# A change to a kernel

A Trainium2 kernel in raw Bass. Each change is traced through the code before it is run; then its result is given, and at the end why.

## The inputs

From the reference program:

~~~python
D_MODEL = 1024
BATCH = 1
SEQ = 256
DEPTH = 1
HEAD_DIM = 64
SB_HEADS = (D_MODEL // 2) // HEAD_DIM
DIFF_HEADS = (D_MODEL // 2) // (2 * HEAD_DIM)
SB_WIDTH = SB_HEADS * HEAD_DIM
DIFF_WIDTH = DIFF_HEADS * 2 * HEAD_DIM
MIX_WIDTH = SB_WIDTH + DIFF_WIDTH
IN_WIDTH = 3 * MIX_WIDTH
D_FF = -(-8 * D_MODEL // (3 * 256)) * 256
Q_BLOCK = 128
ROPE_THETA = 10000.0
NORM_EPS = 1e-6
SUBLN_EPS = 1e-5
DEPTH_2 = 2
N_Q_HEADS = 8
N_KV_HEADS = 2
Q_PER_KV = N_Q_HEADS // N_KV_HEADS
WINDOW = 128
ATTN_BLOCK = 128
ATTN_Q_WIDTH = N_Q_HEADS * HEAD_DIM
ATTN_KV_WIDTH = N_KV_HEADS * HEAD_DIM
N_RET_HEADS = 8
RET_KEY_DIM = 32
RET_VAL_DIM = 64
RET_CHUNK = 128
RET_QK_WIDTH = N_RET_HEADS * RET_KEY_DIM
RET_V_WIDTH = N_RET_HEADS * RET_VAL_DIM
D_FF_DENSE = 2816
N_EXPERTS = 8
TOP_K = 2
D_FF_EXPERT = 1408
N_DENSE_LAYERS = (DEPTH_2 + 1) // 2
N_MOE_LAYERS = DEPTH_2 // 2
IN_WIDTH_2 = sum(IN_SIZES)
DEEPNORM_ALPHA = (2 * DEPTH_2) ** 0.25
DEEPNORM_BETA = (8 * DEPTH_2) ** -0.25
def setup_inputs(seed=0):
    out = dict(first_inputs(seed))
    for name, value in second_inputs(seed + 1).items():
        if name != "x":
            out[name + "_2"] = value
    return out
def setup_inputs(seed=0):
    import zlib
    import numpy as np
    out = dict(_drawn_inputs(seed))
    spreads = {}
    factors = {'diff_q_norm_g': 4.317,
     'diff_k_norm_g': 5.42,
     'lambda_q1': 55.884,
     'lambda_k2': 2.822,
     'diff_subln_g': 4.792,
     'ffn_norm_g': 4.291,
     'ln_emb_g_2': 2.692,
     'ln_emb_b_2': 2.697,
     'b_gate_2': 52.355,
     'sink_logits_2': 61.75,
     'decay_fwd_2': 21.896,
     'decay_bwd_2': 22.016,
     'w_o_attn_2': 2.729,
     'router_b_2': 52.558}
    for name, (base, spread) in spreads.items():
        noise = np.random.default_rng([zlib.crc32(name.encode()), seed]).standard_normal(out[name].shape)
        drawn = base * np.exp(spread * noise) if base else spread * noise
        out[name] = jnp.asarray(drawn.astype(out[name].dtype))
    for name, factor in factors.items():
        out[name] = (out[name] * factor).astype(out[name].dtype)
    return out
~~~

## The kernel

This version passes the check below. Parts that the changes do not touch are left out, as marked.

~~~python
import math
from contextlib import ExitStack
import numpy as np
import concourse.bass as bass
from concourse import mybir
F32 = mybir.dt.float32
F32R = mybir.dt.float32r
U32 = mybir.dt.uint32
ALU = mybir.AluOpType
ACT = mybir.ActivationFunctionType
AX = mybir.AxisListType
P = 128
T = 256
TT = T // P
D = 1024
KT = D // P
# ... lines 17 to 26 left out
LOOP = PAIRS_DENSE - TAIL
# ... lines 28 to 45 left out
RAW_MOE = 2 * RING
# ... lines 47 to 110 left out
def two_blocks(nc, A, const_dram, out):
    with ExitStack() as ctx:
        def sb(name, shape, dt=F32):
            return ctx.enter_context(nc.sbuf_tensor(name, shape, dt))
        def sem(name):
            return ctx.enter_context(nc.semaphore(name))
# ... lines 117 to 124 stand in the diff
        h_lo_t = sb("h_lo_t", [P, 2, T], F32R)
        zeros = sb("zeros", [P, 512], F32R)
        x = sb("x", [P, TT, D])
        gb = sb("gb", [P, 2, D])
        const = sb("const", list(CONST_TABLE.shape))
        small = sb("small", [P, 768])
        scr_at = nc.sbuf_base + (-nc.sbuf_base) % 32
        scr = sb("scr", [P, 16896])
        ps = ctx.enter_context(nc.psum_tensor("ps", [P, 8, 512], F32))
# ... lines 134 to 154 left out
        normed = area(14848, TT, D)
        d_a, d_e = [s_a, area(3072, 4, 384)], [s_b, area(14848, 4, 384)]
        silu_t, hid = area(4096, 2, T), area(4608, 2, T)
# ... lines 158 to 161 left out
        flat = lambda v: v[:, :, :].rearrange("p k t -> p (k t)")
        wd_hi = [None, flat(mt_hi), over("wd_hi2", scr_at, 6144, UNIT)[:, :], over("wd_hi3", scr_at, 10240, UNIT)[:, :]]
        wd_lo = [None, flat(mt_lo), over("wd_lo2", scr_at, 8192, UNIT)[:, :], over("wd_lo3", scr_at, 12288, UNIT)[:, :]]
        wo_hi, wo_lo = over("wo_hi", scr_at, 5888, UNIT)[:, :], over("wo_lo", scr_at, 7936, UNIT)[:, :]
        raw_moe = [raw[:, (U_MOE + k) % RING, :] for k in range(RING)] + [area(at, UNIT) for at in (0, 2048, 4096)]
        wh_moe = [w_hi[:, (U_MOE + k) % RING, :] for k in range(RING)] + [flat(mt_hi)]
        wl_moe = [w_lo[:, (U_MOE + k) % RING, :] for k in range(RING)] + [flat(mt_lo)]
        xg_hi = [over("xg_hi0", scr_at, 6144, 1024), over("xg_hi1", scr_at, 7168, 1024)]
        xg_lo = [over("xg_lo0", scr_at, 8192, 1024), over("xg_lo1", scr_at, 9216, 1024)]
        h_hi_m = over("h_hi_m", scr_at, 10240, FT * P)
        h_lo_m = over("h_lo_m", scr_at, 10240 + FT * P, FT * P)
        y_hi = over("y_hi", scr_at, 10240 + 2 * FT * P, 1024)
        y_lo = over("y_lo", scr_at, 11264 + 2 * FT * P, 1024)
# ... lines 175 to 181 stand in the diff
        spill_told = area(16384, TT, SPILLS, 2)
        spill_of = area(16400, TT, 3, SPILLS, EXPERTS)
        spill_qty = area(16544, TT, 3, SPILLS)
        spill_in = area(16576, TT, 3, EXPERTS)
        spill_on = area(16640, SPILLS, EXPERTS)
        spill_tmp = area(16664, 3, EXPERTS)
# ... lines 188 to 200 left out
        y_mix = area(9984, 2, TT, D)
        merged = area(0, TT, D)
# ... lines 203 to 226 left out
        slot_of = sb("slot_of", [P, 2 * PASSES])[:, :].rearrange("p (e c) -> p e c", c=2)
        spill = sb("spill", [P, 2 * SPILLS], mybir.dt.int32)
        idx_u = sb("idx_u", [P, TT, 8], U32)
        slot_token = sb("slot_token", [P, PASSES], U32)
        x_dram = nc.dram_tensor("x_dram", (T, D), F32, kind="Internal").ap()
        rw_hi = sb("rw_hi", [P, KT * 8], F32R)
        rw_lo = sb("rw_lo", [P, KT * 8], F32R)
        rw_raw = sb("rw_raw", [P, KT * 8])
        rb = tiny(184, 8)
        logit_t = sb("logit_t", [EXPERTS, T])
        spare = tiny(764, 1)
        raw_landed = [sem(f"raw_landed{i}") for i in range(RING)]
        raw_moe_landed = [raw_landed[(U_MOE + k) % RING] for k in range(RING)] + [sem(f"raw_moe_landed{i}") for i in range(RING)]
        hi_ready, lo_ready, unit_used = sem("hi_ready"), sem("lo_ready"), sem("unit_used")
# ... lines 241 to 246 stand in the diff
        x_turned, xg_hi_ready, xg_ready = sem("x_turned"), sem("xg_hi_ready"), sem("xg_ready")
        y_hi_ready, y_ready, pick_ready = sem("y_hi_ready"), sem("y_ready"), sem("pick_ready")
        act_step, dve_step, pool_step = sem("act_step"), sem("dve_step"), sem("pool_step")
        x_landed = [sem(f"x_landed{t}") for t in range(TT)]
        consts_landed, small1_landed = sem("consts_landed"), sem("small1_landed")
        gb_landed, gb_used = sem("gb_landed"), sem("gb_used")
        var_ready, rstd_ready = sem("var_ready"), sem("rstd_ready")
        rows_ready, rows_turned, xt_hi_ready, xt_ready = sem("rows_ready"), sem("rows_turned"), sem("xt_hi_ready"), sem("xt_ready")
        zeroed = sem("zeroed")
        stored = sem("stored")
        S = {}
        def ev(name):
            if name not in S:
                S[name] = sem(name)
            return S[name]
        block = ctx.enter_context(nc.Block())
        class Chain:
            def __init__(self, engine, step):
                self.engine, self.step, self.n = engine, step, 0
            def __call__(self, ins):
                self.n += 1
                ins.then_inc(self.step, 1)
                self.engine.wait_ge(self.step, self.n)
        def wait_evacuated(eng, q):
# ... lines 271 to 276 stand in the diff
        def _(sp):
            sp.dma_start(x[:, 0, :], A["x"][0, 0:P, :]).then_inc(x_landed[0], 16)
            sp.dma_start(ident, const_dram[:, 0:P]).then_inc(ev("ident_landed"), 16)
            sp.dma_start(x[:, 1, :], A["x"][0, P:T, :]).then_inc(x_landed[1], 16)
            first = k_major(A["w_in"][0])[:, :, IN1[0][1]:IN1[0][1] + 256]
            whole = raw[:, 0, :].rearrange("p (k n) -> p k n", k=KT)
# ... lines 283 to 289 left out
            def fill(place, landed, first, second, width):
                for half, src in ((0, first), (1, second)):
                    dst = place[:, half * width:(half + 1) * width]
                    if len(src.shape) == 3:
                        dst = dst.rearrange("p (k n) -> p k n", k=src.shape[1])
                    elif len(src.shape) == 4:
                        dst = dst.rearrange("p (e k n) -> p e k n", e=src.shape[1], k=src.shape[2])
                    sp.dma_start(dst, src).then_inc(landed, 16)
# ... lines 298 to 329 left out
            def load_moe(m, e):
# ... lines 331 to 345 left out
                dst = raw_moe[m % RAW_MOE][:, 0:rows * width].rearrange("p (k n) -> p k n", n=width)
                sp.dma_start(dst[:, 0:2], v[:, 0:2]).then_inc(raw_moe_landed[m % RAW_MOE], 16)
                sp.dma_start(dst[:, 2:], v[:, 2:]).then_inc(raw_moe_landed[m % RAW_MOE], 16)
# ... lines 349 to 372 left out
        def _(pool):
# ... lines 374 to 379 left out
            def load_norm(n):
                if n:
                    pool.wait_ge(gb_used, n)
                for i, v in enumerate(norms[n]):
                    if v is not None:
                        pool.dma_start(gb[:, i, :], row(v, D)).then_inc(gb_landed, 16)
# ... lines 386 to 389 left out
            pool.wait_ge(unit_used, 2)
# ... lines 391 to 470 left out
        def _(act):
            link = Chain(act, act_step)
            A_ = nc.scalar.activation
            def split_hi(u, slot, count):
                act.wait_ge(raw_landed[slot], count * 32)
                if not (isinstance(u, int) and u < RING):
                    act.wait_ge(unit_used, u - RING + 1)
                A_(w_hi[:, slot, :], raw[:, slot, :], ACT.Copy).then_inc(hi_ready, 1)
            def split_to(u, dst, used):
                act.wait_ge(raw_landed[u % RING], (u // RING + 1) * 32)
                act.wait_ge(unit_used, used)
                A_(dst, raw[:, u % RING, :], ACT.Copy).then_inc(hi_ready, 1)
# ... lines 483 to 485 left out
            def evac(u, q, dst, src, func=ACT.Copy):
                act.wait_ge(unit_used, u + 1)
                A_(dst, src, func).then_inc(evacuated[q % 2], 1)
            def fetch_table(func):
                A_(spare, table("ones")[:, 0:1], func)
            def take_turned(n, t, half):
                act.wait_ge(rows_turned, 4 * n + 2 * t + half + 1)
                A_(xt_hi[:, 4 * half:4 * half + 4, t * P:(t + 1) * P],
                   ps[:, 2 + 2 * t + half, :].rearrange("p (k s) -> p k s", k=4), ACT.Copy).then_inc(xt_hi_ready, 1)
# ... lines 495 to 505 left out
            def first_norm():
# ... lines 507 to 511 left out
                A_(w_hi[:, 0, 0:1024], raw[:, 0, 0:1024], ACT.Copy).then_inc(ev("first_hi"), 1)
# ... lines 513 to 517 left out
                A_(w_hi[:, 0, 1024:2048], raw[:, 0, 1024:2048], ACT.Copy).then_inc(hi_ready, 1)
                take_turned(0, 1, 0)
                take_turned(0, 1, 1)
            def root(n, src, dst):
                act.wait_ge(ev("group_var"), n + 1)
                A_(dst, src, ACT.Sqrt).then_inc(ev("group_root"), 1)
# ... lines 524 to 526 left out
            def unit1(n):
# ... lines 528 to 531 left out
                dst = {"q": qT[:, 2 * second:2 * second + 2, :], "k": kT[:, 2 * second:2 * second + 2, :],
# ... lines 533 to 548 left out
            def sb_pv(g):
                act.wait_ge(ev("sb_pv"), g + 1)
                A_(mt_hi[:, 2 * g:2 * g + 2, :], ps[:, 6 + g, :].rearrange("p (k t) -> p k t", k=2), ACT.Copy).then_inc(ev("sb_mt_hi"), 1)
# ... lines 552 to 558 left out
            def d_t(_):
                for i in range(2):
                    act.wait_ge(ev("d_turned"), i + 1)
                    A_(dqkT[i], ps[:, 2 + 2 * i:4 + 2 * i, :].rearrange("p b (k t) -> p (b k) t", k=2), ACT.Copy).then_inc(ev("d_copied"), 1)
# ... lines 563 to 570 left out
            def d_x(g):
                act.wait_ge(ev("d_probs_turned"), g + 1)
                A_(s_c[:, 2:4, :], ps[:, 6:8, 0:384], ACT.Copy).then_inc(ev("d_probsT"), 1)
            def d_norm(_):
                for b in range(2):
                    act.wait_ge(ev("d_out_turned"), b + 1)
                    A_(mt_hi[:, 4 + 2 * b:6 + 2 * b, :], ps[:, 2 + b, :].rearrange("p (k t) -> p k t", k=2), ACT.Copy).then_inc(ev("d_mt_hi"), 1)
            def wo(n):
                act.wait_ge(unit_used, U_WO + n + 1)
# ... lines 580 to 582 left out
                act.wait_ge(ev("lam_sums"), 1)
                A_(lam2, lam2, ACT.Exp).then_inc(ev("lam_exp"), 1)
            tasks = {"unit": unit1, "sb_z": sb_z, "sb_cum": sb_cum, "sb_pv": sb_pv, "rot": rot, "d_t": d_t, "d_s": d_s,
                     "d_p": lambda g: None, "d_x": d_x, "d_pv": lambda g: None, "d_rows": lambda _: root(2, ss[:, 0:8], rs[:, 0:8]),
                     "d_norm": d_norm, "wo_half": lambda n: None, "wo": wo}
            for name, n in ORDER1:
# ... lines 589 to 598 stand in the diff
                split_hi(u + 2 + RING, (s0[0] + 2) % RING, count[2])
            def counts(u0, extra):
                return [(u0 + j + RING) // RING + 1 + extra for j in range(3)]
            def ffn(u0, q0, h0):
                with act.Fori(0, LOOP) as i:
                    ffn_pair(u0 + i * 3, (u0, q0), h0 + i * 2, [i + c for c in counts(u0, 0)])
# ... lines 605 to 612 stand in the diff
                    if i + 1 < TAIL:
                        split_to(ut + 3 * i + 5, wd_hi[i + 1], ut)
                fetch_table(ACT.Sqrt)
                split_to(ut + 3 * TAIL + 2, w_hi[:, (u0 + 2) % RING, :], ut + 2 * TAIL + 1)
            norm(1)
            ffn(U_FFN1, Q_FFN1, H_FFN1)
            norm(2, fetch=False)
            def mixer(l):
                U, Q = U_MIX[l], Q_MIX[l]
                def evac_wide(n, tiles=range(TT)):
                    done = [evacuated[(Q + n - 1 + t) % 2] for t in range(TT)]
                    for t in tiles:
                        if t:
                            act.wait_ge(unit_used, U + n + 1)
# ... lines 627 to 629 left out
                        if n == 8:
                            A_(vr[:, t, :], src, ACT.Copy).then_inc(done[t], 1)
                        else:
                            A_(sg[:, n // 10, t, :], src, ACT.Silu).then_inc(done[t], 1)
                def unit(n):
                    src = ps[:, (Q + n) % 2, :]
                    two = src.rearrange("p (t c) -> p t c", t=2)
                    if n == 0:
                        evac_wide(1, [0])
                        act.wait_ge(unit_used, U + 1)
# ... lines 640 to 643 left out
                    else:
                        act.wait_ge(unit_used, U + n + 1)
                    done = evacuated[(Q + n) % 2]
                    if n in (2, 3):
                        A_(qaT[:, 2 * n - 4:2 * n - 2, :], two, ACT.Copy).then_inc(done, 1)
                    elif n == 4:
# ... lines 650 to 652 left out
                        A_(va, src[:, T:2 * T].rearrange("p (t c) -> p t c", t=2), ACT.Copy).then_inc(done, 1)
                    elif n == 5:
                        A_(qrT, two, ACT.Copy).then_inc(done, 1)
                    elif n == 6:
                        A_(krT, two, ACT.Copy, scale=32 ** -0.5).then_inc(done, 1)
# ... lines 658 to 683 left out
                def gqa_t(g):
                    act.wait_ge(ev("g_turned"), 2 * l + g + 1)
                    A_(g_t, ps[:, 2:6, :].rearrange("p h (k t) -> p h k t", k=2), ACT.Copy).then_inc(ev("g_probsT"), 1)
                def gqa_out(_):
                    for b in range(2):
                        act.wait_ge(ev("attn_turned"), 2 * l + b + 1)
                        A_(mt_hi[:, 2 * b:2 * b + 2, :], ps[:, 2 + b, :].rearrange("p (k t) -> p k t", k=2), ACT.Copy).then_inc(ev("attn_hi"), 1)
# ... lines 691 to 693 left out
                def ret_t(b):
                    act.wait_ge(ev("ret_turned"), 2 * l + b + 1)
                    A_(mt_hi[:, 4 + 2 * b:6 + 2 * b, :], ps[:, 2 + b, :].rearrange("p (k t) -> p k t", k=2), ACT.Copy).then_inc(ev("ret_hi"), 1)
                def merge(c):
                    for b in (2 * c, 2 * c + 1):
                        act.wait_ge(ev("merged_turned"), 4 * l + b + 1)
                        A_(xt_hi[:, 2 * b:2 * b + 2, :], ps[:, 2 + b, :].rearrange("p (k t) -> p k t", k=2), ACT.Copy).then_inc(ev("merged_hi"), 1)
# ... lines 701 to 728 left out
            A_(rw_hi[:, :], rw_raw[:, :], ACT.Copy).then_inc(ev("router_hi"), 1)
# ... lines 730 to 732 left out
            A_(logit_t[:, :], ps[0:EXPERTS, 2, 0:T], ACT.Copy).then_inc(ev("logit_t"), 1)
            act.wait_ge(ev("top_diff"), 1)
            A_(tw[:, :, 0:1], tw[:, :, 0:1], ACT.Exp).then_inc(ev("top_exp"), 1)
            def split_moe(m):
# ... lines 737 to 741 left out
                act.wait_ge(unit_used, U_MOE + m - W_MOE + 1 if m >= W_MOE else U_MIX[1] + 23)
                A_(wh_moe[s][:, 0:width], raw_moe[k][:, 0:width], ACT.Copy).then_inc(hi_ready, 1)
            def take_rows(e, half, bank):
                act.wait_ge(x_turned, 2 * e + half + 1)
                A_(xg_hi[e % 2][:, half * 512:half * 512 + 512], ps[:, bank, :], ACT.Copy).then_inc(xg_hi_ready, 1)
            def expert(e):
                m, u = PER_EXPERT * e, U_MOE + PER_EXPERT * e
                more = e + 1 < PASSES
                def silu(c):
                    act.wait_ge(unit_used, u + 4 * c + 2)
                    n = CHUNKS[c][1]
                    A_(silu_m[:, 0:n], ps[:, 0, 0:n], ACT.Silu).then_inc(silued, 1)
                def take_hidden(c):
                    act.wait_ge(hid_turned, 3 * e + c + 1)
                    first, n = DOWN_TILES[c]
                    A_(h_hi_m[:, first * P:(first + n) * P], ps[:, 0 if c == 2 else 2, 0:n * P], ACT.Copy).then_inc(hid_hi_m, 1)
                def take_y(c):
                    act.wait_ge(unit_used, u + 17 + c)
                    A_(y_hi[:, c * 512:c * 512 + 512], ps[:, 3 - 2 * c, :], ACT.Copy).then_inc(y_hi_ready, 1)
# ... lines 761 to 813 left out
        def _(dve):
            link = Chain(dve, dve_step)
            TTo, TS, STT, CP = nc.vector.tensor_tensor, nc.vector.tensor_scalar, nc.vector.scalar_tensor_tensor, nc.vector.tensor_copy
            def split_lo(u, slot):
                dve.wait_ge(hi_ready, u + 1)
                TTo(w_lo[:, slot, :], raw[:, slot, :], w_hi[:, slot, :].bitcast(F32), ALU.subtract).then_inc(lo_ready, 1)
# ... lines 820 to 825 left out
            def low_of(dst_lo, dst_hi, bank, wait_for, count, done):
                dve.wait_ge(wait_for, count)
                TTo(dst_lo, ps[:, bank, :].rearrange("p (k t) -> p k t", k=2), dst_hi.bitcast(F32), ALU.subtract).then_inc(done, 1)
            def part_stats(t, c):
                return nc.vector.bn_stats(stats[:, t, c, :], x[:, t, c * 512:(c + 1) * 512])
            def norm(n, rms=False, turned=True, ready=None, begun=0, early=(), after=()):
# ... lines 832 to 836 left out
                def head(t):
                    link(nc.vector.bn_aggr(mv[:, t, :], stats[:, t, :, :]))
                    if rms:
                        link(TTo(ms[:, t:t + 1], mv[:, t, 0:1], mv[:, t, 0:1], ALU.mult))
                        TS(ms[:, t:t + 1], ms[:, t:t + 1], mv[:, t, 1:2], RMS_EPS, ALU.add, ALU.add).then_inc(var_ready, 1)
                    else:
                        TS(ms[:, t:t + 1], mv[:, t, 1:2], LN_EPS, None, ALU.add).then_inc(var_ready, 1)
                def tail(t):
                    dve.wait_ge(rstd_ready, 2 * n + t + 1)
                    link(nc.vector.reciprocal(rstd[:, t:t + 1], rstd[:, t:t + 1]))
                    for c in (slice(0, 512), slice(512, D)):
                        if rms:
                            STT(normed[:, t, c], x[:, t, c], rstd[:, t:t + 1], gb[:, 0, c], ALU.mult, ALU.mult).then_inc(rows_ready, 1)
                        else:
                            link(STT(x[:, t, c], x[:, t, c], mv[:, t, 0:1], gb[:, 0, c], ALU.subtract, ALU.mult))
                            STT(x[:, t, c], x[:, t, c], rstd[:, t:t + 1], gb[:, 1, c], ALU.mult, ALU.add).then_inc(rows_ready, 1)
                def low(t, half):
                    if turned:
                        dve.wait_ge(xt_hi_ready, 4 * n + 2 * t + half + 1)
                        k, s = slice(4 * half, 4 * half + 4), slice(t * P, (t + 1) * P)
                        TTo(xt_lo[:, k, s], ps[:, 2 + 2 * t + half, :].rearrange("p (k s) -> p k s", k=4),
                            xt_hi[:, k, s].bitcast(F32), ALU.subtract).then_inc(xt_ready, 1)
# ... lines 859 to 882 left out
            def group_rstd(n, eps, width, groups):
                TS(ss[:, 0:groups], ss[:, 0:groups], 1.0 / width, eps, ALU.mult, ALU.add).then_inc(ev("group_var"), 1)
# ... lines 885 to 888 left out
            def take_low(t, half):
                dve.wait_ge(xt_hi_ready, 2 * t + half + 1)
                k, s = slice(4 * half, 4 * half + 4), slice(t * P, (t + 1) * P)
                TTo(xt_lo[:, k, s], ps[:, 2 + 2 * t + half, :].rearrange("p (k s) -> p k s", k=4),
                    xt_hi[:, k, s].bitcast(F32), ALU.subtract).then_inc(xt_ready, 1)
            def first_norm():
# ... lines 895 to 899 left out
                TS(ms[:, 0:1], ms[:, 0:1], mv[:, 0, 1:2], RMS_EPS, ALU.add, ALU.add).then_inc(var_ready, 1)
                dve.wait_ge(gb_landed, 16)
                dve.wait_ge(x_landed[1], 16)
                for t in range(TT):
                    if t:
                        dve.wait_ge(ev("second_squared"), 1)
                        TS(ms[:, 1:2], ss[:, 0:1], 1.0 / D, RMS_EPS, ALU.mult, ALU.add).then_inc(var_ready, 1)
# ... lines 907 to 912 left out
                TTo(w_lo[:, 0, 0:1024], raw[:, 0, 0:1024], w_hi[:, 0, 0:1024].bitcast(F32), ALU.subtract).then_inc(ev("first_lo"), 1)
# ... lines 914 to 919 left out
                TTo(w_lo[:, 0, 1024:2048], raw[:, 0, 1024:2048], w_hi[:, 0, 1024:2048].bitcast(F32), ALU.subtract).then_inc(lo_ready, 1)
# ... lines 921 to 925 left out
            def mixing_weights():
                dve.wait_ge(small1_landed, 16 * 7)
                link(TTo(lam4[:, 0:3:2, :], lam4[:, 0:3:2, :], lam4[:, 1:4:2, :], ALU.mult))
                nc.vector.tensor_reduce(lam2, lam4[:, 0:3:2, :], AX.X, ALU.add).then_inc(ev("lam_sums"), 1)
# ... lines 930 to 953 left out
            def sb_cum(g):
                dve.wait_ge(ev("sb_acc"), g + 1)
                TTo(s_a, ps[:, 2:6, 0:384], s_a, ALU.add).then_inc(ev("sb_sum"), 1)
# ... lines 957 to 960 left out
            def rot(i):
# ... lines 962 to 970 left out
                TTo(v, v, rt, ALU.add).then_inc(ev("rotated"), 1)
# ... lines 972 to 1003 left out
            def d_rows(_):
# ... lines 1005 to 1007 left out
                link(nc.vector.tensor_reduce(ss[:, 0:8].rearrange("p (t h) -> p t h", t=TT), sq, AX.X, ALU.add))
# ... lines 1009 to 1017 left out
            def add_unit(u, q, n, alpha):
                dve.wait_ge(unit_used, u + 1)
                v = x[:, :, n * 256:(n + 1) * 256]
                STT(v, v, alpha, ps[:, q % 2, :].rearrange("p (t c) -> p t c", t=2), ALU.mult, ALU.add).then_inc(evacuated[q % 2], 1)
# ... lines 1022 to 1030 left out
                     "wo_half": lambda n: None,
                     "wo": lambda n: add_unit(U_WO + n, 12 + n, n, 1.0)}
            for name, n in ORDER1:
                if (name, n) == ("sb_z", 0):
                    dve.wait_ge(consts_landed, 16)
                if (name, n) == ("rot", 0):
# ... lines 1037 to 1048 stand in the diff
                split_lo(u + 2 + RING, (s0[0] + 2) % RING)
            def add_acc(n, alpha):
                def part(t, c):
                    if (t, c) == (1, 1):
                        dve.wait_ge(unit_used, U_MIX[n])
                    else:
                        dve.wait_ge(acc_done, 3 * n + 2 * t + c + 1)
                    v = x[:, t, c * 512:(c + 1) * 512]
                    link(STT(v, v, alpha, ps[:, 2 + 2 * t + c, :], ALU.mult, ALU.add))
                return part
            def ffn(u0, q0, h0):
                with dve.Fori(0, LOOP) as i:
                    ffn_pair(u0 + i * 3, (u0, q0), h0 + i * 2)
                ut, ht = u0 + 3 * LOOP, h0 + 2 * LOOP
# ... lines 1063 to 1070 stand in the diff
                    if i + 1 < TAIL:
                        split_lo_to(ut + 3 * i + 5, wd_hi[i + 1], wd_lo[i + 1])
            norm(1, rms=True, begun=1, after=[U_FFN1 + 2])
            ffn(U_FFN1, Q_FFN1, H_FFN1)
            norm(2, ready=add_acc(0, 1.0), after=[U_MIX[0] + 2])
            def mixer(l):
                U, Q = U_MIX[l], Q_MIX[l]
                def unit(n):
                    if n in (12, 14, 16, 18):
                        c = (n - 12) // 2
                        dve.wait_ge(ev("b_row"), 16 * (4 * l + c + 1))
                        for t in range(TT):
                            if t:
                                dve.wait_ge(unit_used, U + n + 1)
                            else:
                                dve.wait_ge(ev("first_rows"), 7 * l + PAIRS.index(n - 1) + 1)
                            bank = (Q + n - 1 + t) % 2
                            TTo(gates[:, t, c * 512:(c + 1) * 512], ps[:, bank, :], b_row, ALU.add).then_inc(evacuated[bank], 1)
                    split_next(U + n)
                def log_decay(_):
                    dve.wait_ge(ev("lg_exp"), l + 1)
                    TS(lg_t[:, 2, :], lg_t[:, 1, :], 1.0, None, ALU.add).then_inc(ev("lg_one"), 1)
                    dve.wait_ge(ev("lg_ln"), l + 1)
                    link(TS(ss[:, 0:16], lg_t[:, 2, :], -1.0, -1.0, ALU.add, ALU.mult))
                    link(TTo(ss[:, 0:16], lg_t[:, 1, :], ss[:, 0:16], ALU.add))
                    link(nc.vector.reciprocal(rs[:, 0:16], lg_t[:, 2, :]))
                    link(TTo(ss[:, 0:16], ss[:, 0:16], rs[:, 0:16], ALU.mult))
                    link(TTo(lg, lg, ss[:, 0:16], ALU.add))
# ... lines 1099 to 1153 left out
                def ret_var(b):
                    dve.wait_ge(ev("ret_squared"), 2 * l + b + 1)
                    link(nc.vector.tensor_reduce(ss[:, 0:16].rearrange("p (w h) -> p w h", h=4), y_sq[b], AX.X, ALU.add))
                    TS(ss[:, 0:16], ss[:, 0:16], 1.0 / 64, LN_EPS, ALU.mult, ALU.add).then_inc(ev("group_var"), 1)
                def ret_norm(b):
# ... lines 1159 to 1164 left out
                    TTo(sg[:, 0, :, c], sg[:, 0, :, c], sg[:, 1, :, c], ALU.add).then_inc(ev("ret_rows"), 1)
# ... lines 1166 to 1169 left out
                def ya_out(n):
                    q, c = Q + 19 + n, slice(n * 512, n * 512 + 512)
                    dve.wait_ge(unit_used, U + 19 + n + 1)
                    dve.wait_ge(ev("gate_ready"), 2 * l + 1)
                    TTo(y_mix[:, 0, :, c], product_banks(n), gates[:, :, c], ALU.mult).then_inc(evacuated[q % 2], 1)
                def yr(n):
                    q, c = Q + 21 + n, slice(n * 512, n * 512 + 512)
                    dve.wait_ge(unit_used, U + 21 + n + 1)
                    dve.wait_ge(ev("gate_ready"), 2 * l + 2)
                    TTo(y_mix[:, 1, :, c], product_banks(n), gates[:, :, D + n * 512:D + n * 512 + 512], ALU.mult).then_inc(evacuated[q % 2], 1)
                    wait_evacuated(dve, q - 2)
                    wait_evacuated(dve, q)
                    TTo(merged[:, :, c], y_mix[:, 0, :, c], y_mix[:, 1, :, c], ALU.add).then_inc(ev("merged_rows"), 1)
# ... lines 1183 to 1185 left out
                def add_out(t, c):
                    q = Q + 23 + 2 * t + c
                    if t:
                        dve.wait_ge(unit_used, U + 26 + c)
# ... lines 1190 to 1192 left out
                    STT(v, v, ALPHA, ps[:, q % 2, :], ALU.mult, ALU.add).then_inc(evacuated[q % 2], 1)
# ... lines 1194 to 1212 left out
            dve.wait_ge(xt_ready, 4 * 6)
# ... lines 1214 to 1236 left out
            TTo(sel8[:, 0, :, :], sel8[:, 0, :, :], sel8[:, 1, :, :], ALU.add).then_inc(ev("selected"), 1)
# ... lines 1238 to 1258 left out
            def take_rows(e, half, bank):
                dve.wait_ge(xg_hi_ready, 2 * e + half + 1)
                v = slice(half * 512, half * 512 + 512)
                TTo(xg_lo[e % 2][:, v], ps[:, bank, :], xg_hi[e % 2][:, v].bitcast(F32), ALU.subtract).then_inc(xg_ready, 1)
# ... lines 1263 to 1266 left out
            def expert(e):
                m, u = PER_EXPERT * e, U_MOE + PER_EXPERT * e
                more = e + 1 < PASSES
                def gate_up(c):
                    dve.wait_ge(unit_used, u + 4 * c + 4)
# ... lines 1272 to 1326 left out
            def add_moe(e, c):
                done = 2 * (e - EXPERTS + 1) + c + 1
                dve.wait_ge(ev("scattered"), done)
                for t in range(TT):
                    v = x[:, t, c * 512:(c + 1) * 512]
                    last = STT(v, v, ALPHA if e < EXPERTS else 1.0, ps[:, 4 + 2 * t + c, :], ALU.mult, ALU.add)
# ... lines 1333 to 1352 left out
        def _(pe):
            MM, TR = nc.tensor.matmul, nc.tensor.transpose
            def product(dst, a_hi, a_lo, b_hi, b_lo, start, stop):
                MM(dst, a_hi, b_hi, start=start, stop=False)
                MM(dst, a_hi, b_lo, start=False, stop=False)
                return MM(dst, a_lo, b_hi, start=False, stop=stop)
            def weights_still(s, col, dst, xh=xt_hi, xl=xt_lo, step=256, fresh=None):
                for k in range(KT):
                    if fresh is not None and k % 4 == 0:
                        pe.wait_ge(xt_ready, 4 * fresh + 3 + k // 4 if fresh else 2 + k // 2)
                    if fresh == 0 and k == 4:
                        pe.wait_ge(lo_ready, 1)
# ... lines 1365 to 1370 stand in the diff
                    tok = slice(t * P, (t + 1) * P)
                    last = product(dst, xh[:, k0 + k, tok], xl[:, k0 + k, tok], w_hi[:, s, w], w_lo[:, s, w], start and k == 0, stop and k == nk - 1)
                return last
            def begin(u, q):
                pe.wait_ge(lo_ready, u + 1)
                if q >= 2:
# ... lines 1377 to 1395 left out
            def unit1(n):
# ... lines 1397 to 1401 left out
                for c in range(2):
                    dst = ps[:, n % 2, c * 256:(c + 1) * 256]
                    last = weights_still(s, c * P, dst, fresh=0 if n == 0 else None) if IN1[n][0] in "qk" else tokens_still(s, c, dst)
                last.then_inc(unit_used, 1)
# ... lines 1406 to 1479 left out
            def wo_half(n):
# ... lines 1481 to 1484 left out
                MM(ps[:, (12 + n) % 2, :], zeros[:, 0:P], zeros[:, :], start=True, stop=False)
                for t in range(TT):
                    for k in range(KT // 2):
                        w = slice(k * 256, k * 256 + 256)
                        tok, s = slice(t * P, (t + 1) * P), (U_WO + n) % RING
                        product(ps[:, (12 + n) % 2, t * 256:(t + 1) * 256], mt_hi[:, k, tok], mt_lo[:, k, tok],
                                w_hi[:, s, w], w_lo[:, s, w], False, False)
            def wo(n):
# ... lines 1493 to 1496 left out
                for t in range(TT):
                    for k in range(KT // 2 if n < 2 else 0, KT):
                        w = slice(k * 256, k * 256 + 256)
                        tok, s = slice(t * P, (t + 1) * P), u % RING
                        last = product(ps[:, (12 + n) % 2, t * 256:(t + 1) * 256], mt_hi[:, k, tok], mt_lo[:, k, tok],
                                       w_hi[:, s, w], w_lo[:, s, w], n >= 2 and k == 0, n >= 2 and k == KT - 1)
                if n < 2:
                    last = MM(ps[:, (12 + n) % 2, :], zeros[:, 0:P], zeros[:, :], start=False, stop=True)
                last.then_inc(unit_used, 1)
            tasks = {"unit": unit1, "sb_z": sb_z, "sb_cum": sb_cum, "sb_pv": sb_pv, "rot": lambda n: None, "d_t": d_t,
                     "d_s": d_s, "d_p": lambda n: None, "d_x": d_x, "d_pv": d_pv, "d_rows": lambda n: None, "d_norm": d_norm,
                     "wo_half": wo_half, "wo": wo}
            for name, n in ORDER1:
                tasks[name](n)
            def ffn_pair(u, s0, half_q, fresh=None):
                for j in range(2):
# ... lines 1513 to 1523 stand in the diff
                    tok = slice(t * P, (t + 1) * P)
                    for c in range(2):
                        w = slice(j * 1024 + c * 512, j * 1024 + (c + 1) * 512)
                        last = product(ps[:, 2 + 2 * t + c, :], h_hi_t[:, j, tok], h_lo_t[:, j, tok], w_hi[:, s, w], w_lo[:, s, w],
                                       fresh is not None and j == 0, False)
                    return last
                for j in range(2):
                    pe.wait_ge(evacuated[(s0[1] + j) % 2], half_q[j] + 1)
                    for t in range(TT):
                        last = down(j, t)
                last.then_inc(unit_used, 1)
            def ffn(u0, q0, fresh):
                ffn_pair(u0, (u0, q0), [(q0 + j) // 2 for j in range(2)], fresh)
                with pe.Fori(1, LOOP) as i:
                    ffn_pair(u0 + i * 3, (u0, q0), [i + (q0 + j) // 2 for j in range(2)])
                ut, norm = u0 + 3 * LOOP, fresh + 1
                def gate_up(i, j):
# ... lines 1541 to 1548 stand in the diff
                    pe.wait_ge(lo_ready, ut + 3 * i + 3)
                    tok = slice(t * P, (t + 1) * P)
                    for j in range(2):
                        pe.wait_ge(evacuated[(q0 + j) % 2], LOOP + i + 1 + (q0 + j) // 2)
                        w = slice(j * 1024 + c * 512, j * 1024 + (c + 1) * 512)
                        last = product(ps[:, 2 + 2 * t + c, :], h_tail_hi[i][:, j, tok], h_tail_lo[i][:, j, tok], hi[:, w], lo[:, w],
# ... lines 1555 to 1565 left out
                last.then_inc(unit_used, 1)
# ... lines 1567 to 1575 left out
                last.then_inc(unit_used, TAIL - 1)
# ... lines 1577 to 1579 left out
            def mixer(l):
                U, Q = U_MIX[l], Q_MIX[l]
# ... lines 1582 to 1588 left out
                def wide_unit(n, part):
# ... lines 1590 to 1593 left out
                    last.then_inc(unit_used, 1)
                def by_rows(n, fresh=None):
                    for t in range(TT):
                        if t and fresh is not None:
                            turn_rows(fresh, x, [1])
                        for part in range(2):
                            if fresh is not None:
                                pe.wait_ge(xt_ready, 4 * fresh + 2 * t + part + 1)
# ... lines 1602 to 1604 left out
                            if t:
                                last.then_inc(unit_used, 1)
                def unit(n):
# ... lines 1608 to 1624 left out
                    last.then_inc(unit_used, 1)
# ... lines 1626 to 1692 left out
                def half_product(n):
# ... lines 1694 to 1705 left out
                    last.then_inc(unit_used, 1)
# ... lines 1707 to 1715 left out
                def out(_):
# ... lines 1717 to 1734 left out
                    part(1, 1, True).then_inc(unit_used, 1)
                    part(2, 1, True).then_inc(unit_used, 1)
                    turn_half(3 + 2 * l, x, 0, 0)
                    part(0, 1, False).then_inc(unit_used, 1)
                    turn_half(3 + 2 * l, x, 0, 1)
                    part(3, 1, False).then_inc(unit_used, 1)
# ... lines 1741 to 1753 left out
            pe.wait_ge(xt_ready, 4 * 6)
# ... lines 1755 to 1769 left out
            MM(ps[:, 3, 16:24], ones, second, start=False, stop=True).then_inc(ev("ranked"), 1)
# ... lines 1771 to 1786 left out
            def scatter(e, c, stop=False):
                pe.wait_ge(y_ready, 2 * e + c + 1)
                pe.wait_ge(pick_ready, e + 1)
                for t in range(TT):
                    tok, v, dst = slice(t * P, (t + 1) * P), slice(c * 512, c * 512 + 512), ps[:, 4 + 2 * t + c, :]
# ... lines 1792 to 1794 left out
            def expert(e):
# ... lines 1796 to 1798 left out
                def rows(p):
                    kind, c, half = EXPERT_UNITS[p]
                    n, s = CHUNKS[c][1], (e * PER_EXPERT + p) % W_MOE
                    bank = 0 if kind == "G" else 1
# ... lines 1803 to 1818 left out
                    last.then_inc(unit_used, 1)
                def turn_hidden(c):
                    pe.wait_ge(hid_rows, 3 * e + c + 1)
                    first, n = DOWN_TILES[c]
                    bank = 0 if c == 2 else 2
# ... lines 1824 to 1830 left out
                def down(p):
# ... lines 1832 to 1843 left out
                    last.then_inc(unit_used, 1)
# ... lines 1845 to 1927 left out
~~~

## The check

Each version is built for the chip and then run in the instruction-level simulator with its race detector on. The run must end, and the outputs must be finite and agree with the reference within bounds. A version can fail by a data race, a semaphore race, a deadlock, NaN or inf, wrong values, a read of memory that it has not written, or a refusal by the build. The simulator fills memory that was never written with NaN and refuses most reads of bytes that still belong to an earlier tile.

## Change 1, to the kernel above

~~~diff
--- before.py
+++ after.py
@@ -117,8 +117,8 @@
         raw = sb("raw", [P, RING, UNIT])
         w_hi = sb("w_hi", [P, RING, UNIT], F32R)
         w_lo = sb("w_lo", [P, RING, UNIT], F32R)
-        xt_hi = sb("xt_hi", [P, KT, T], F32R)
-        xt_lo = sb("xt_lo", [P, KT, T], F32R)
+        xt = sb("xt", [P, KT, 2, T], F32R)
+        xt_hi, xt_lo = xt[:, :, 0, :], xt[:, :, 1, :]
         mt_hi = sb("mt_hi", [P, KT, T], F32R)
         mt_lo = sb("mt_lo", [P, KT, T], F32R)
         h_hi_t = sb("h_hi_t", [P, 2, T], F32R)
@@ -175,7 +175,7 @@
         silu_m = area(15872, 512)
         hid_m = const[:, 512:1024]
         pick_now = [h_hi_t[:, 0, :], h_lo_t[:, 0, :]]
-        x_rows = [flat(xt_hi)[:, 0:D].bitcast(F32), flat(xt_hi)[:, D:2 * D].bitcast(F32), flat(xt_lo)[:, 0:D].bitcast(F32)]
+        x_rows = [xt[:, 2 * i:2 * i + 2, :, :].rearrange("p k a t -> p (k a t)").bitcast(F32) for i in range(3)]
         pick = area(10240, TT, EXPERTS, P)
         told = area(12288, TT, EXPERTS, 2)
         spill_pick = area(15104, TT, SPILLS, P)
@@ -241,6 +241,7 @@
         evacuated = [sem("evacuated0"), sem("evacuated1")]
         silu_ready, hid_ready, hid_hi = sem("silu_ready"), sem("hid_ready"), sem("hid_hi")
         acc_done = sem("acc_done")
+        gate_done, gate_low, gate_summed, up_low = sem("gate_done"), sem("gate_low"), sem("gate_summed"), sem("up_low")
         silued, hid_rows, hid_turned = sem("silued"), sem("hid_rows"), sem("hid_turned")
         hid_hi_m, hid_pair = sem("hid_hi_m"), sem("hid_pair")
         x_stored, rows_gathered = [sem(f"x_stored{t}") for t in range(TT)], [sem(f"rows_gathered{i}") for i in range(3)]
@@ -271,6 +272,8 @@
             eng.wait_ge(evacuated[q % 2], q // 2 + 1)
         def rows_place(e):
             return (2, 1) if e == EXPERTS + 2 else (e % 2, e // 2 + 1)
+        def dense_banks(r):
+            return (ps[:, 6, :], ps[:, 7, :]) if r else (ps[:, 0, :], ps[:, 1, :])
         def k_major(w):
             return w.rearrange("(k p) n -> p k n", p=P)
         @block.sync
@@ -589,10 +592,17 @@
                 if (name, n) == ("rot", 0):
                     mixing_weights()
                 tasks[name](n)
+            def take_lows(h, j, r, used):
+                gate, up = dense_banks(r)
+                act.wait_ge(gate_done, h + 1)
+                A_(silu_t[:, j, :], gate[:, T:2 * T], ACT.Copy).then_inc(gate_low, 1)
+                act.wait_ge(gate_summed, h + 1)
+                A_(silu_t[:, j, :], silu_t[:, j, :], ACT.Silu).then_inc(silu_ready, 1)
+                act.wait_ge(unit_used, used)
+                A_(hid[:, j, :], up[:, T:2 * T], ACT.Copy).then_inc(up_low, 1)
             def ffn_pair(u, s0, h, count):
                 for j in range(2):
-                    act.wait_ge(unit_used, u + j + 1)
-                    A_(silu_t[:, j, :], ps[:, (s0[1] + j) % 2, 0:T], ACT.Silu).then_inc(silu_ready, 1)
+                    take_lows(h + j, j, (s0[1] + j) % 2, u + j + 1)
                     act.wait_ge(hid_ready, h + j + 1)
                     A_(h_hi_t[:, j, :], hid[:, j, :], ACT.Copy).then_inc(hid_hi, 1)
                     split_hi(u + j + RING, (s0[0] + j) % RING, count[j])
@@ -605,8 +615,7 @@
                 ut, ht = u0 + 3 * LOOP, h0 + 2 * LOOP
                 for i in range(TAIL):
                     for j in range(2):
-                        act.wait_ge(unit_used, ut + 2 * i + j + 1)
-                        A_(silu_t[:, j, :], ps[:, (q0 + j) % 2, 0:T], ACT.Silu).then_inc(silu_ready, 1)
+                        take_lows(ht + 2 * i + j, j, (q0 + j) % 2, ut + 2 * i + j + 1)
                         act.wait_ge(hid_ready, ht + 2 * i + j + 1)
                         A_(h_tail_hi[i][:, j, :], hid[:, j, :], ACT.Copy).then_inc(hid_hi, 1)
                         split_to(ut + 3 * i + 3 + j, w_hi[:, (u0 + j) % RING, :], ut + 2 * i + j + 1)
@@ -1037,12 +1046,18 @@
                     mixing_weights()
                 tasks[name](n)
             residual_whole(Q_FFN1)
+            def take_sums(r, j, h):
+                gate, up = dense_banks(r)
+                dve.wait_ge(gate_low, h + j + 1)
+                TTo(silu_t[:, j, :], gate[:, 0:T], silu_t[:, j, :], ALU.add).then_inc(gate_summed, 1)
+                dve.wait_ge(up_low, h + j + 1)
+                link(TTo(hid[:, j, :], up[:, 0:T], hid[:, j, :], ALU.add))
             def ffn_pair(u, s0, h):
                 for j in range(2):
                     bank = (s0[1] + j) % 2
+                    take_sums(bank, j, h)
                     dve.wait_ge(silu_ready, h + j + 1)
-                    up = ps[:, bank, T:2 * T]
-                    TTo(hid[:, j, :], up, silu_t[:, j, :], ALU.mult).then_inc(hid_ready, 1)
+                    TTo(hid[:, j, :], hid[:, j, :], silu_t[:, j, :], ALU.mult).then_inc(hid_ready, 1)
                     dve.wait_ge(hid_hi, h + j + 1)
                     TTo(h_lo_t[:, j, :], hid[:, j, :], h_hi_t[:, j, :].bitcast(F32), ALU.subtract).then_inc(evacuated[bank], 1)
                     split_lo(u + j + RING, (s0[0] + j) % RING)
@@ -1063,8 +1078,9 @@
                 for i in range(TAIL):
                     for j in range(2):
                         bank = (q0 + j) % 2
+                        take_sums(bank, j, ht + 2 * i)
                         dve.wait_ge(silu_ready, ht + 2 * i + j + 1)
-                        TTo(hid[:, j, :], ps[:, bank, T:2 * T], silu_t[:, j, :], ALU.mult).then_inc(hid_ready, 1)
+                        TTo(hid[:, j, :], hid[:, j, :], silu_t[:, j, :], ALU.mult).then_inc(hid_ready, 1)
                         dve.wait_ge(hid_hi, ht + 2 * i + j + 1)
                         TTo(h_tail_lo[i][:, j, :], hid[:, j, :], h_tail_hi[i][:, j, :].bitcast(F32), ALU.subtract).then_inc(evacuated[bank], 1)
                         split_lo(ut + 3 * i + 3 + j, (u0 + j) % RING)
@@ -1365,6 +1381,17 @@
                     w = slice(k * step + col, k * step + col + P)
                     last = product(dst, w_hi[:, s, w], w_lo[:, s, w], xh[:, k, :], xl[:, k, :], k == 0, k == KT - 1)
                 return last
+            def both_still(s, col, dst, fresh=None):
+                for k in range(KT):
+                    if fresh is not None and k % 4 == 0:
+                        pe.wait_ge(xt_ready, 4 * fresh + 3 + k // 4)
+                    w = slice(col + k * P, col + (k + 1) * P)
+                    if k == 0:
+                        MM(dst, w_hi[:, s, w], xt[:, k, :, :].rearrange("p a t -> p (a t)"), start=True, stop=False)
+                    last = MM(dst[:, 0:T], w_lo[:, s, w], xt_hi[:, k, :], start=False, stop=False)
+                    if k:
+                        last = MM(dst, w_hi[:, s, w], xt[:, k, :, :].rearrange("p a t -> p (a t)"), start=False, stop=k == KT - 1)
+                return last
             def tokens_still(s, t, dst, xh=xt_hi, xl=xt_lo, k0=0, nk=KT, step=256, col=0, width=256, start=True, stop=True):
                 for k in range(nk):
                     w = slice(k * step + col, k * step + col + width)
@@ -1513,11 +1540,9 @@
                     s, bank = (s0[0] + j) % RING, (s0[1] + j) % 2
                     pe.wait_ge(lo_ready, u + j + 1)
                     pe.wait_ge(evacuated[bank], half_q[j])
-                    weights_still(s, 0, ps[:, bank, 0:T], step=P, fresh=fresh if j == 0 else None)
-                    for k in range(KT):
-                        w = slice(1024 + k * P, 1024 + (k + 1) * P)
-                        last = product(ps[:, bank, T:2 * T], w_hi[:, s, w], w_lo[:, s, w], xt_hi[:, k, :], xt_lo[:, k, :], k == 0, k == KT - 1)
-                    last.then_inc(unit_used, 1)
+                    gate, up = dense_banks(bank)
+                    both_still(s, 0, gate, fresh=fresh if j == 0 else None).then_inc(gate_done, 1)
+                    both_still(s, 1024, up).then_inc(unit_used, 1)
                 s = (s0[0] + 2) % RING
                 pe.wait_ge(lo_ready, u + 3)
                 def down(j, t):
@@ -1541,8 +1566,9 @@
                     s, bank = (u0 + j) % RING, (q0 + j) % 2
                     pe.wait_ge(lo_ready, ut + 3 * i + j + 1)
                     pe.wait_ge(evacuated[bank], LOOP + i + (q0 + j) // 2)
-                    weights_still(s, 0, ps[:, bank, 0:T], step=P)
-                    weights_still(s, 1024, ps[:, bank, T:2 * T], step=P).then_inc(unit_used, 1)
+                    gate, up = dense_banks(bank)
+                    both_still(s, 0, gate).then_inc(gate_done, 1)
+                    both_still(s, 1024, up).then_inc(unit_used, 1)
                 def down(i, t, c):
                     hi = wd_hi[i] if i else w_hi[:, (u0 + 2) % RING, :]
                     lo = wd_lo[i] if i else w_lo[:, (u0 + 2) % RING, :]
~~~

### Trace

**Step 1: the hunks, in the diff's order.**
- SBUF: `xt_hi` and `xt_lo` become halves of `xt [P, KT, 2, T]` F32R.
- `x_rows` becomes three pieces of `xt`, k 0 to 5.
- New semaphores: `gate_done`, `gate_low`, `gate_summed`, `up_low`.
- `dense_banks(r)`: banks 0 and 1 for r = 0, banks 6 and 7 for r = 1.
- ScalarE: `take_lows` writes `silu_t` and `hid` from columns T:2T, in `ffn_pair` and the tail.
- VectorE: `take_sums` adds columns 0:T into `silu_t` and `hid`, the second add inside `link`, in `ffn_pair` and the tail; the product now reads `hid`.
- TensorE: `both_still` replaces the three-product sums, with 512-column outputs, in `ffn_pair` and the tail.

**Step 2: layout of `xt`.** The old size was 2 × 8 × 256 words per partition; the new size is 8 × 2 × 256, so there is no growth. `xt[:, k, :, :].rearrange("p a t -> p (a t)")` is 512 adjacent F32R elements, hi then lo. The moving limit is 512 and the output fills one 2 KiB bank, both legal. `xt_hi[:, k, s]` steps 512 words between k; every step stays in the partition. A row of `x_rows` is 2 × 2 × 256 = 1024 = D words, and 2i+2 reaches 6 of 8. The lines that gather into `x_rows` are left out, as is any other use of `flat(xt_hi)`; nothing printed conflicts.

**Step 3: the sums in `both_still`.** Does the bank start cleanly? At k = 0 the first matmul is `MM(dst, w_hi..., start=True, stop=False)` over all 512 columns. The Trainium skill's PSUM page says such a matmul clears the bits of the bank and overwrites. Next, `w_lo` × `xt_hi` adds to 0:T, whose bits are now set. For k = 1 to 7 the low product comes first, then the wide one, and k = 7 has stop. Columns 0:T hold w_hi·x_hi + w_lo·x_hi and T:2T hold w_hi·x_lo; their sum is the old three-term product. Gate reads from 0 + k·128 and up from 1024 + k·128, as before. For fresh = 1, k = 0 waits for `xt_ready` 7 and k = 4 for 8; 7 covers (t = 1, half 0), so both token tiles of k 0 to 3 exist in hi and lo.

**Step 4: bank reuse.** Banks 0 and 1 now share `evacuated[0]`. Could bank 1 still hold unit 15 of `wo`, guarded by `evacuated[1]`? The first MM of FFN1 waits for norm 1's `xt_ready`, which needs all of x, and so the `add_unit` that read bank 1. Within the FFN, pair i waits `evacuated[bank]` for pair i−1. That increment sits on the subtract at the end of the j part, downstream of the gate read (`gate_summed`, ScalarE, `silu_ready`) and of `up_low`. The up read itself is an earlier VectorE instruction in the same queue, which that increment covers; the `link` is taken in step 6.

**Step 5: the handshake for h = 0.** TensorE: gate, `gate_done` = 1; up, `unit_used`. ScalarE: wait `gate_done` 1, copy, `gate_low` = 1, wait `gate_summed` 1. VectorE: wait `gate_low` 1, add, `gate_summed` = 1, wait `up_low` 1. ScalarE: Silu, `silu_ready` = 1, wait `unit_used`, copy the up low part, `up_low` = 1. No cycle arises. One PSUM input per VectorE add is legal. Does ScalarE's early write of `hid[:, j, :]` hit the previous pair's subtract? TensorE waits that subtract's `evacuated` before the gate that raises `gate_done`, so it is ordered. The tail counts `ht + 2 * i + j + 1` continue the loop's 2·LOOP counts.

**Step 6: the `link` inside the loop.** The new line is `link(TTo(hid[:, j, :], up[:, 0:T], hid[:, j, :], ALU.add))`. `Chain.__call__` does `self.n += 1`, `ins.then_inc(self.step, 1)`, `self.engine.wait_ge(self.step, self.n)`. `self.n` is a Python integer fixed while the code is traced. `ffn_pair` on VectorE stands in `with dve.Fori(0, LOOP) as i:`, whose body is traced once; the other counts there carry `i` for that reason. The old `ffn_pair` had no `link`.

Let `dve_step` be N before the loop. The body gets two constant waits: N+1 for j = 0 and N+2 for j = 1.
- Trip 0: the adds raise it to N+1 and N+2, and each wait really waits.
- Trip 1, j = 0: the semaphore is already N+2 when the add issues. `wait_ge(dve_step, N+1)` passes at once, with the add unfinished. For j = 1, N+2 passes too.
- A middle trip, i = 3: it starts at N+6, and both waits pass.
- Last trip: the semaphore ends at N + 2·LOOP, while `self.n` is N+2.

The definition of TAIL is left out, but `wd_hi` has four places and 2816 / 256 is 11 pairs, which points to LOOP = 7. Any LOOP above 1 gives the same failure.

**Step 7: does another wait order the add before the product?** After the `link` comes `dve.wait_ge(silu_ready, h + j + 1)`. ScalarE raises `silu_ready` before it even waits `unit_used` and copies the up low part, so it was met before `up_low` and says nothing of this add. Then `TTo(hid[:, j, :], hid[:, j, :], silu_t[:, j, :], ALU.mult)` reads and rewrites the 256 words that the add is writing. Is VectorE's queue order enough? The VectorE page says the DRAIN does not make a same-engine read-after-write safe and that a semaphore or one intervening operation removes the stale read. Neither stands between the two, so this is an unordered access on trip 1.

**Step 8: what follows the loop.** `self.n` lags by 2·LOOP − 2, so each later `link` on VectorE waits for a value already passed: the tail's `hid` adds, `add_acc` in norm 2, `bn_aggr` to `ms`, `reciprocal` to `STT`, and the decay chain. More read-after-write pairs lose their order. A wait for a value long passed blocks nobody, so no hang results. All increments of `dve_step` seen come from one engine, so the loss shows as unordered memory accesses more than as ambiguous increments.

**Step 9: forecast.** Layout, PSUM bits, banks and the new cross-engine handshake hold. The fault is the statically counted `link` in a runtime loop: from the second trip, the add into `hid` and the product that reads it are unordered on VectorE. It occurs on every schedule and comes before the stale waits after the loop. The race detector should report a data race on `hid`; wrong values would be only a later consequence.

Verdict before the run: it fails with a data race (chance of passing: 4 in 100).

### Result

The version failed with a data race.

~~~text
RaceCondition: Single-core race (core 0)
READ(scr) without proper synchronization with prior op WRITE(scr) which is DVE instruction #156, but this READ is only synchronized with DVE instructions through #155.
Prior Instruction I-3551 : DVE TensorTensor wait:S[up_low]>=R[DVE_tmp_3546] out=[dt.float32@scr_set+4608:[[16896, 128], [1, 256]]] in=[dt.float32@ps_set+512:[[4096, 128], [1, 256]], dt.float32@scr_set+4608:[[16896, 128], [1, 256]]] op=AluOpType.add  update:S[dve_step]++1
Current Instruction I-3554 : DVE TensorTensor wait:S[silu_ready]>=R[DVE_tmp_3546] out=[dt.float32@scr_set+4608:[[16896, 128], [1, 256]]] in=[dt.float32@scr_set+4608:[[16896, 128], [1, 256]], dt.float32@scr_set+4096:[[16896, 128], [1, 256]]] op=AluOpType.mult  update:S[hid_ready]++1
~~~

## Trying a fix

Steps 6 and 7 found this. I-3551 is the `hid` add from `take_sums`, DVE instruction #156, signalling `dve_step`; I-3554 is the product reading scr+4608, ordered only through #155. The wait needs a count that follows `h`, in the loop and the tail.

~~~diff
--- before.py
+++ after.py
@@ -243,4 +243,5 @@
         acc_done = sem("acc_done")
         gate_done, gate_low, gate_summed, up_low = sem("gate_done"), sem("gate_low"), sem("gate_summed"), sem("up_low")
+        up_summed = sem("up_summed")
         silued, hid_rows, hid_turned = sem("silued"), sem("hid_rows"), sem("hid_turned")
         hid_hi_m, hid_pair = sem("hid_hi_m"), sem("hid_pair")
@@ -1052,5 +1053,6 @@
                 TTo(silu_t[:, j, :], gate[:, 0:T], silu_t[:, j, :], ALU.add).then_inc(gate_summed, 1)
                 dve.wait_ge(up_low, h + j + 1)
-                link(TTo(hid[:, j, :], up[:, 0:T], hid[:, j, :], ALU.add))
+                TTo(hid[:, j, :], up[:, 0:T], hid[:, j, :], ALU.add).then_inc(up_summed, 1)
+                dve.wait_ge(up_summed, h + j + 1)
             def ffn_pair(u, s0, h):
                 for j in range(2):
~~~

Each add raises `up_summed` once, and the wait for `h + j + 1` carries the loop's register, as `up_low` does, so every trip waits for its own add. `dve_step` again matches `self.n` after the loop. One more semaphore is taken, with the total in use unseen. A second fault in left-out uses of banks 6 and 7 or of `xt` could still show, but the printed order holds. Chance of passing: 85 in 100.

The patched version passed the check.

The pass confirms that the add and the product are now ordered on every trip and in the tail, and that the build accepts one more semaphore; the patched version was not run on a chip. The patch cures the fault. It gives up no part of the change and adds no order beyond what the `link` was meant to give. No `link` stays in the printed body of `ffn_pair`, so no other place needs mending.

## Why change 1 failed

A wait inside a runtime loop for an increment that every trip makes must have a count that moves with the loop, unless the semaphore is set back on each trip; a constant count is enough only for something that happens once, such as an increment made before the loop. This follows from `Chain` and `dve.Fori` in the code. Before the change, the product read PSUM and `silu_t`, and `hid_ready` and `hid_hi`, counted with `h`, ordered the rest.

A chip run could be harmed too (not run): the VectorE page says DRAIN does not make a same-engine read-after-write safe, though this full-width pair was not itself measured.

The trace in hindsight. The forecast of change 1 was right. Step 6 decided it, and step 7 closed the only escape by showing that `silu_ready` precedes the up add.

LOOP = 7 in step 6 rests on the left-out TAIL, though any LOOP above 1 suffices. The use of banks 6 and 7 before `wo`, and step 2's gathers into `x_rows`, rest partly on left-out lines.

The pass of the patched version settles the doubts on banks, layout and the handshake for the simulator only. Step 8's stale later waits, behind by 2·LOOP − 2, are a second effect of the same line. The patched version lacks them, because no `link` remains in the printed loop body.

To carry over. When a helper that counts semaphore waits in a Python variable is put inside a runtime `Fori`, check that its wait value rises from trip to trip by as much as the trip's increments raise the semaphore, and that its later waits outside the loop still match the semaphore.
